# A change to a kernel

A Trainium2 kernel in raw Bass. Each change is traced through the code before it is run; then its result is given, and at the end why.

## The inputs

From the reference program:

~~~python
D_MODEL = 1024
BATCH = 1
SEQ = 256
DEPTH = 2
HEAD_DIM = 64
DIL_PATTERNS = ((128, 1), (512, 4), (2048, 16))
DIL_HEADS = 4
N_DIL_SUB = DIL_HEADS * len(DIL_PATTERNS)
DIL_QKV = N_DIL_SUB * HEAD_DIM
DIL_OUT = DIL_HEADS * HEAD_DIM
DIL_BLOCK = 64
WIN_HALF = 128
WIN_BLOCK = 128
WIN_Q = D_MODEL
WIN_Q_HEADS = WIN_Q // HEAD_DIM
WIN_KV_HEADS = 4
WIN_KV = WIN_KV_HEADS * HEAD_DIM
N_BRANCH = 2
SPLITS = (DIL_QKV, 2 * DIL_QKV, 3 * DIL_QKV,
          3 * DIL_QKV + WIN_Q, 3 * DIL_QKV + WIN_Q + WIN_KV, 3 * DIL_QKV + WIN_Q + 2 * WIN_KV)
IN_COLS = 3 * DIL_QKV + WIN_Q + 2 * WIN_KV + N_BRANCH * D_MODEL
N_EXPERTS = 16
CAPACITY_FACTOR = 2
D_EXPERT = 1024
RMS_EPS = 1e-6
NEG_INF = -1e30
N_MIXERS = 2
EPS = 1e-6
MEM_LEN = 256
MIX_WIDTH = D_MODEL
MEM_HEADS = 4
MEM_HEAD_DIM = 64
MEM_WIDTH = MEM_HEADS * MEM_HEAD_DIM
SEQ_WIDTH = MIX_WIDTH - MEM_WIDTH
A_HEAD_DIM = 64
A_HEADS = SEQ_WIDTH // A_HEAD_DIM
A_KV_RANK = 256
IDX_HEADS = 8
IDX_DIM = 64
Q_BLOCK = 128
def setup_inputs(seed=0):
    out = dict(first_inputs(seed))
    for name, value in second_inputs(seed + 1).items():
        if name != "x":
            out[name + "_2"] = value
    return out
def setup_inputs(seed=0):
    import zlib
    import numpy as np
    out = dict(_drawn_inputs(seed))
    spreads = {}
    factors = {'mem_norm_2': 8.0,
     'ffn_norm_2': 8.0,
     'a_kv_norm_2': 2.77,
     'b_conv_b_2': 9.134,
     'peer_u_2': 2.906,
     'b_d_skip_2': 3.565,
     'b_out_norm_2': 4.943}
    for name, (base, spread) in spreads.items():
        noise = np.random.default_rng([zlib.crc32(name.encode()), seed]).standard_normal(out[name].shape)
        drawn = base * np.exp(spread * noise) if base else spread * noise
        out[name] = __import__('jax').numpy.asarray(drawn.astype(out[name].dtype))
    for name, factor in factors.items():
        out[name] = (out[name] * factor).astype(out[name].dtype)
    return out
~~~

## The kernel

This version passes the check below. Parts that the changes do not touch are left out, as marked.

~~~python
from contextlib import ExitStack
import concourse.bass as bass
from concourse import mybir
F32 = mybir.dt.float32
U32 = mybir.dt.uint32
ALU = mybir.AluOpType
ACT = mybir.ActivationFunctionType
AX_X = mybir.AxisListType.X
P = 128
NEG = -1.0e30
LOW = -3.0e38
PF = {}
# ... lines 13 to 15 left out
    at = 0
# ... lines 17 to 22 left out
    at = 0
# ... lines 24 to 28 left out
    at = 0
# ... lines 30 to 53 left out
class Lane:
    def __init__(self, e, done, at, in_order):
        self.e, self.done, self.at, self.n, self.in_order, self.met = e, done, at, 0, in_order, {}
    def wait_ge(self, sem, value):
        if value > self.met.get(id(sem), 0):
            self.met[id(sem)] = value
            self.e.wait_ge(sem, value)
    def did(self, inst, *names):
        inst.then_inc(self.done, 1)
        self.n += 1
        for name in names:
            self.at.put(name, self.done, self.n)
        if self.in_order:
            self.wait_ge(self.done, self.n)
    def land(self, inst, sem, count, name=None):
        inst.then_inc(sem, 16)
        count[id(sem)] = count.get(id(sem), 0) + 16
        if name:
            self.at.put(name, sem, count[id(sem)])
class Ring:
    def __init__(self, n):
        self.order, self.held = list(range(n)), {}
    def take(self, name):
        k = self.order.pop(0)
        before, self.held[k] = self.held.get(k), name
        self.order.append(k)
        return k, before
    def keep(self, k):
# ... lines 82 to 87 stand in the diff
        def sb(name, shape, dt=F32):
            return ctx.enter_context(nc.sbuf_tensor(name, shape, dt))
        def sem(name):
            return ctx.enter_context(nc.semaphore(name))
        Y = sb("Y", [P, 2, 1024])
        HT = sb("HT", [P, 8, 256])
        wbuf = sb("wbuf", [P, 7, 4096])
# ... lines 95 to 99 left out
        ar = sb("ar", [P, 16384])
# ... lines 101 to 104 left out
        tensor_done, vector_done, scalar_done, pool_done = (sem(n) for n in (
            "tensor_done", "vector_done", "scalar_done", "pool_done"))
# ... lines 107 to 114 left out
        at = Marks()
        place, shape, in_spare = {}, {}, {}
# ... lines 117 to 119 left out
        def gain(name, c):
            return pf[:, PF[name][0] + c:PF[name][0] + c + 1]
        def B(name):
            a, b = PR[name]
            o = PR["kvn"][0]
            return bc[:, a - o:b - o]
        def small(a, n):
            return sm[:, a:a + n]
        def ps(job):
            return PS[place[job]]
        def two(a, n=None):
            return a.rearrange("p (k t) -> p k t", k=2)
# ... lines 132 to 134 left out
        def drain(steps):
            for _ in steps:
                pass
        TS4 = (0, 2, 4, 6)
        HALVES = [(i, h) for i in range(2) for h in range(2)]
        rdiag, rrow, rrow_eo = Y[:, 0, 0:256].rearrange("p (i t) -> p i t", i=2), Y[:, 0, 256:512], Y[:, 0, 512:768]
# ... lines 141 to 145 left out
        QK = arv(0, 5632, "p (c t) -> p c t", c=22)
        VA = arv(5632, 7168, "p (i n) -> p i n", i=2)
        VW = arv(7168, 7680, "p (i n) -> p i n", i=2)
        GT = arv(7680, 11776, "p (c t) -> p c t", c=16)
        OAT = arv(15622, 16134, "p (c t) -> p c t", c=2)
        OAE = OAT.rearrange("p c (t e) -> p c e t", e=2)
        OBT = arv(0, 2048, "p (c t) -> p c t", c=8)
        MT = arv(2048, 4096, "p (c t) -> p c t", c=8)
        tb_dil = [arv(11776 + 512 * k, 12288 + 512 * k) for k in range(3)]
        pb_dil = [arv(7680 + 1024 * k, 8704 + 1024 * k) for k in range(4)]
        HE = HT[:, :, :].rearrange("p c (t e) -> p c e t", e=2)
# ... lines 157 to 181 stand in the diff
            for s in range(4):
                local, *wide = heads = [4 * g + s for g in range(3)]
                pv = [(f"m{l}.oa{s // 2}", 64 * (s % 2), 0, 256, k, 0, VA[:, k, 64 * local:64 * local + 64], k == 0, False)
# ... lines 185 to 190 left out
                for i in range(2):
# ... lines 192 to 199 left out
                    us.append({
                        "scores": [(0, 0, 256, q[0], kk[0]), (1, 0, 128, q[1], kk[1][:, qs]), (1, 128, 128, q[2], kk[2][:, qs])],
# ... lines 202 to 208 stand in the diff
                    us[-1]["pv"] = [(*x, p) for both in zip(*pvs[s - 1:]) for x, p in zip(both, (s - 1, s))]
                    us[-1]["close"] = [f"m{l}.oa{s // 2}"]
            return us
        def win_units(l):
            mx = small(48, 32)
            us = []
            for kvp in range(2):
                for j in range(4):
                    for i in range(2):
# ... lines 218 to 232 left out
                        for k in range(2):
                            for r in range(2):
                                kv = 2 * kvp + r
                                pv.append((f"m{l}.ob{t}", 64 * r, 256 * (j % 2), 256, 2 * r + k, 0,
                                           VW[:, k, 64 * kv:64 * kv + 64], k == 0, k == 1, u // 2))
                        us.append({
# ... lines 239 to 245 stand in the diff
        PA = arv(0, 1024, "p (i n) -> p i n", i=2)
# ... lines 247 to 308 left out
                               "to": range(4), "nb": 4, "pair": hp, "i": i, "ni": tiles, "pv": pv if last else [],
# ... lines 310 to 388 left out
        def wtile(name):
            k, nk, n = shape[name]
            return wbuf[:, k, 0:nk * n].rearrange("p (k n) -> p k n", k=nk)
        def sync_program(S):
            count, tiles = {}, Ring(7)
            def load_parts(name, src, nk, n):
                k, before = tiles.take(name)
                if before:
                    S.wait_ge(*at[f"{before}.used"])
# ... lines 398 to 403 left out
            def table(name, src, n, k, before):
                if before:
                    S.wait_ge(*at[f"{before}.used"])
# ... lines 407 to 410 left out
            def mixer_tiles(l):
# ... lines 412 to 419 left out
                def dil_table(s):
                    table(f"m{l}.cd{s}", I["cd"][s], 768, s % 2, f"m{l}.cd{s - 2}" if s > 1 else f"m0.cw{2 + s}" if l else None)
                def win_table(t):
# ... lines 423 to 428 stand in the diff
                for s in range(2):
# ... lines 430 to 440 left out
                load(f"m{l}.wb1", I["w_branch_b"][l], 512, 8, 512)
# ... lines 442 to 447 stand in the diff
                         ("g", 5): (1, (m + "cw2.used", m + "cw3.used", m + "wb1.used")),
                         ("g", 6): (2, (m + "win.pv7", m + "mt3")),
# ... lines 450 to 486 left out
            for l in range(2):
                mixer_tiles(l)
                S.wait_ge(*at[f"m{l}.win.pv7"])
# ... lines 490 to 545 left out
        def tensor_program(T):
            banks = Ring(8)
            def take(job, keep=False):
                k, before = banks.take(job)
                if before:
                    T.wait_ge(*at[f"{before}.out"])
                place[job] = k
                if keep:
                    banks.keep(k)
                return PS[k]
            def release(job):
                banks.release(place[job])
            def mm(o, pairs):
                for n, (l, r) in enumerate(pairs):
                    m = T.e.matmul(o, l, r, start=(n == 0), stop=(n == len(pairs) - 1))
                return m
# ... lines 562 to 593 left out
            def proj_T(job, v, a, *names, rhs=HT):
                b = take(job)
                for k, pairs in chunks(v, a, rhs):
                    m = mm(b[:, 256 * k:256 * k + 256], pairs)
                T.did(m, job, *names)
            def proj_M(job, v, e, c0, n, *names):
                b = take(job)
                T.did(mm(b[:, 0:n], [(HE[:, c, e, :], v[:, c, c0:c0 + n]) for c in range(v.shape[1])]), job, *names)
            def proj_N(job, v, i, c0, n, *names, lhs=HT):
                b = take(job)
                T.did(mm(b[:, 0:n], [(lhs[:, c, 128 * i:128 * i + 128], v[:, c, c0:c0 + n])
                                     for c in range(v.shape[1])]), job, *names)
            def tile(name):
                T.wait_ge(*at[name])
                return wtile(name)
# ... lines 609 to 648 left out
            def raw(p, i, k, before, src=X):
                T.wait_ge(*at[before])
# ... lines 651 to 679 left out
            def residual(p, lhs, made, nxt):
                for half in range(2):
                    v = tile(f"{p}wo{half}")
                    for i in range(2):
                        b = take(f"{p}r{half}{i}")
                        for c in range(8):
                            T.wait_ge(*at[made[c]])
                            if (half, i, c) == (1, 1, 4):
                                for x, k in ((0, 0), (0, 1), (1, 0)):
# ... lines 689 to 696 stand in the diff
                    if job in ("q0", "q2"):
                        yield
                        continue
                    if job == "q4":
                        b = take(f"m{l}.q4")
                        for k in range(2):
                            for c in range(8):
                                if k == 0:
                                    scaled_pair(f"m{l}", c)
                                m = T.e.matmul(b[:, 256 * k:256 * k + 256], v[:, c, 128 * k:128 * k + 128], HE[:, c],
                                               start=(c == 0), stop=(c == 7))
# ... lines 708 to 737 stand in the diff
                for name in ("q20", "q18", "q16", "vw0", "vw1"):
                    T.wait_ge(*at[f"{p}{name}.out"])
                side = gates(l)
                for _ in attend(f"m{l}.win", with_bufs(win_units(l), tb_win, pb_win), 2):
                    next(side, None)
                drain(side)
# ... lines 744 to 746 left out
                for j in TS4:
# ... lines 748 to 757 stand in the diff
                for q in range(3):
# ... lines 759 to 773 left out
            def experts(l, extra):
# ... lines 775 to 872 left out
                drain(extra)
            given = {}
            def out_product(half, i, chunks, keep=False):
# ... lines 876 to 881 left out
                for c in todo:
                    T.wait_ge(*at["mm.o.out" if c > 5 else f"ma.os{c // 2}.out"])
# ... lines 884 to 1138 left out
            def stage(l, i, after, side, rate):
                acc = [take(f"acc{l}{i}.{n}", keep=True) for n in range(2)]
                routed[0] = False
                for q in range(4):
# ... lines 1143 to 1160 left out
                    drain(nxt)
                drain(side)
# ... lines 1163 to 1177 left out
        def vector_program(V):
            def copy(o, i, *names):
                V.did(V.e.tensor_copy(o, i), *names)
            def tt(o, a, b, op, *names):
                V.did(V.e.tensor_tensor(o, a, b, op), *names)
            def ts(o, i, s1, s2, op0, op1, *names):
                if op1 is None:
                    V.did(V.e.tensor_scalar(o, i, s1, None, op0), *names)
                else:
                    V.did(V.e.tensor_scalar(o, i, s1, s2, op0, op1), *names)
            def stt(o, i, s, i1, op0, op1, *names):
                V.did(V.e.scalar_tensor_tensor(out=o, in0=i, scalar=s, in1=i1, op0=op0, op1=op1), *names)
            def red(o, i, op, *names):
                V.did(V.e.tensor_reduce(o, i, AX_X, op), *names)
# ... lines 1192 to 1233 left out
            def first_mixer_norm(l):
# ... lines 1235 to 1241 left out
                copy(rrow, ps(p + ".rr")[:, 0:256])
# ... lines 1243 to 1255 stand in the diff
                      f"{p}.ss{i}{h}")
            def evac(job, dst, scale=1.0):
                V.wait_ge(*at[job])
                src = ps(job)[:, 0:512] if len(dst.shape) == 3 else ps(job)[:, 0:dst.shape[1]]
                src = two(src) if len(dst.shape) == 3 else src
                if scale == 1.0:
                    copy(dst, src, job + ".out")
                else:
                    ts(dst, src, scale, None, ALU.mult, None, job + ".out")
            def attend(p, units, lag, nt, after=None):
                for k in range(len(units) + lag + 1):
                    yield
                    if k < len(units):
                        u = units[k]
                        if k >= nt:
                            V.wait_ge(*at[f"{p}.t{k - nt}.{4 * ((len(units[k - nt]['blk']) - 1) // 4)}"])
                        if "sink" in u:
                            copy(u["tb"][:, 256:514:257], u["sink"])
                        for gi, g in enumerate(u["soft"]):
                            for n, (bi, c0, w, tab, col0) in enumerate(g["parts"]):
# ... lines 1276 to 1281 left out
                                dst = u["tb"][:, col0:col0 + w]
                                if len(tab.shape) == 3:
                                    src, dst = two(src), two(dst)
                                V.did(V.e.tensor_tensor_reduce(dst, src, tab, 1.0, g["m"] if n else LOW, ALU.add, ALU.max,
# ... lines 1286 to 1294 stand in the diff
                        recip(u["den"], u["den"])
                        for gi, g in enumerate(u["soft"]):
# ... lines 1297 to 1300 left out
                    if 0 <= j < len(units):
                        u, nb = units[j], len(units[j]["blk"])
                        for c in range(0, nb, 4):
                            if (j + c // 4) % 2 == 0:
                                job, m = f"{p}.t{j}.{c}", min(4, nb - c)
                                V.wait_ge(*at[job])
                                if u["before"] >= 0:
                                    V.wait_ge(*at[f"{p}.pv{u['before']}"])
# ... lines 1309 to 1316 left out
            def residual(p, nxt, gname):
                V.wait_ge(*at[nxt + ".wr"])
                tt(wr, wr, pf[:, PF[gname][0]:PF[gname][0] + 8].unsqueeze(2).to_broadcast([P, 8, 16]), ALU.mult, nxt + ".wrg")
                for half in range(2):
                    for i in range(2):
                        V.wait_ge(*at[f"{p}r{half}{i}"])
                        x = half_of(X, i, half)
                        tt(x, x, ps(f"{p}r{half}{i}")[:, :], ALU.add, f"{p}r{half}{i}.out")
                        if (half, i) == (1, 0):
# ... lines 1326 to 1328 left out
                            scaled(nxt, 0)
# ... lines 1330 to 1352 stand in the diff
                        copy(OAE[:, 0, :, :], two(ps(f"{p}oa0")[:, 0:256]), f"{p}oa0.out")
# ... lines 1354 to 1360 stand in the diff
                V.wait_ge(*at[f"m{l}.dil.pv3"])
                def heads_b(j):
                    m = j // 4
                    if j % 4 == 3 and m % 2 == 0:
                        V.wait_ge(*at[f"{p}ob{m}"])
                        copy(OBT[:, 2 * m:2 * m + 2, :], two(ps(f"{p}ob{m}")[:, :]), f"{p}ob{m}.out")
                side = gates(l)
                for n, _ in enumerate(attend(f"m{l}.win", with_bufs(win_units(l), tb_win, pb_win), 2, 3, heads_b)):
# ... lines 1369 to 1383 stand in the diff
                for q in range(3):
# ... lines 1385 to 1400 left out
            def experts(l, extra):
# ... lines 1402 to 1442 left out
                V.wait_ge(*at[f"{p}g0.w5.used"])
# ... lines 1444 to 1481 left out
                drain(extra)
# ... lines 1483 to 1821 left out
            def stage(l, i, after, side, rate):
                routed[0] = False
                for q in range(4):
# ... lines 1825 to 1838 left out
                    drain(nxt)
                drain(side)
# ... lines 1841 to 1880 left out
        def scalar_program(A):
            count = {}
            def copy(o, i, *names):
                A.did(A.e.copy(o, i), *names)
            def act(o, i, f, *names, **kw):
                A.did(A.e.activation(o, i, f, **kw), *names)
# ... lines 1887 to 1924 left out
            def evac(job, dst, scale=1.0):
                A.wait_ge(*at[job])
                src = ps(job)[:, 0:512] if len(dst.shape) == 3 else ps(job)[:, 0:dst.shape[1]]
                src = two(src) if len(dst.shape) == 3 else src
                if scale == 1.0:
                    copy(dst, src, job + ".out")
                else:
                    act(dst, src, ACT.Copy, job + ".out", scale=scale)
            def attend(p, units, lag, nt, after=None):
                for k in range(len(units) + lag + 1):
                    yield
                    if k < len(units):
                        u = units[k]
                        A.wait_ge(*at[f"{p}.nm{k}"])
                        if k >= nt:
                            A.wait_ge(*at[f"{p}.t{k - nt}.{4 * ((len(units[k - nt]['blk']) - 1) // 4)}"])
                        for gi, g in enumerate(u["soft"]):
                            a0, n = g["cols"]
                            bi, c0, _, tab, _ = g["parts"][0]
                            names = [f"{p}.e{k}"] if gi + 1 == len(u["soft"]) else []
                            if tab is None:
                                act(u["tb"][:, a0:a0 + n], ps(f"{p}.s{k}.{bi}")[:, c0:c0 + n], ACT.Exp,
# ... lines 1947 to 1953 stand in the diff
                        for c in range(0, nb, 4):
                            if (j + c // 4) % 2:
                                job, m = f"{p}.t{j}.{c}", min(4, nb - c)
                                A.wait_ge(*at[job])
                                if u["before"] >= 0:
                                    A.wait_ge(*at[f"{p}.pv{u['before']}"])
# ... lines 1960 to 1969 stand in the diff
                for i, h in HALVES if l else HALVES[2:]:
                    if (i, h) == (1, 0):
                        gained_part(f"m{l}", f"norm_mix{l}", 0, 1)
# ... lines 1973 to 1983 stand in the diff
                A.wait_ge(*at[f"{p}oa1"])
                copy(OAE[:, 1, :, :], two(ps(f"{p}oa1")[:, 0:256]), f"{p}oa1.out")
                def heads_b(j):
                    m = j // 4
# ... lines 1988 to 1997 stand in the diff
                        A.wait_ge(*at[f"zd{q - 1}"])
# ... lines 1999 to 2018 left out
            def experts(l, extra):
# ... lines 2020 to 2053 left out
                drain(extra)
# ... lines 2055 to 2107 left out
            def prep_both():
                for half in range(2):
                    A.wait_ge(*at[f"ma.r{half}0.out"])
# ... lines 2111 to 2117 left out
                for half in range(2):
                    A.wait_ge(*at[f"ma.r{half}1.out"])
# ... lines 2120 to 2237 left out
            def route(l, i, q):
# ... lines 2239 to 2243 left out
                if before:
                    A.wait_ge(*at[before + ".ss"])
# ... lines 2246 to 2272 left out
            def stage(l, i, after, side, rate):
                before = {(0, 1): "00", (1, 0): "01", (1, 1): "10"}
                routed[0] = False
                for q in range(4):
# ... lines 2277 to 2280 left out
                    for j in range(32 * q, 32 * q + 32):
# ... lines 2282 to 2291 left out
                        elif (l, i) in before:
                            A.wait_ge(*at[f"dm{before[l, i]}.{124 + j}"])
# ... lines 2294 to 2300 left out
                    drain(nxt)
                drain(side)
# ... lines 2303 to 2329 left out
        def pool_program(G):
            count, rows = {}, Ring(10)
            rows.held = dict(enumerate(shape["rows"]))
# ... lines 2333 to 2338 stand in the diff
            def gather(l, i):
                for j in range(128):
                    if (l, i) == (0, 0) and j in (0, 16):
                        G.wait_ge(*at[f"rt000.ix{j // 16}"])
                    elif j % 32 == 0:
                        G.wait_ge(*at[f"rt{l}{i}{j // 32}.ix"])
                    name = f"g{l}{i}.{j}"
                    k, before = rows.take(name)
                    G.wait_ge(*at[f"{before}.used"])
# ... lines 2348 to 2351 left out
                    if (l, i, j) == (0, 0, 0):
                        power("p0.ms1", "p0.r1", rstd2[:, 1:2], rstd2[:, 1:2])
# ... lines 2354 to 2359 stand in the diff
            for i in range(2):
                power(f"fin.ms{i}", f"fin.r{i}", small(12 + i, 1), small(14 + i, 1))
            power("mc.ms", "mc.r", rstd2, rstd2)
            for x in range(24):
                    h, i = x // 4 * 2 + x % 2, x // 2 % 2
                    w = 128 + 128 * i
                    G.wait_ge(*at["ma.bh"])
                    G.wait_ge(*at[f"ma.mask{i}"])
                    if x > 3:
                        G.wait_ge(*at[f"ma.bm{x - 4}.used"])
# ... lines 2370 to 2376 left out
        def with_bufs(units, tbuf, pbuf):
            for k, u in enumerate(units):
                u["tb"], u["pb"], u["before"] = tbuf[k % len(tbuf)], pbuf[u["pair"] % len(pbuf)], u["pair"] - len(pbuf)
            return units
# ... lines 2381 to 2383 left out
        at.counting = False
# ... lines 2385 to 2395 left out
        def _(e):
            vector_program(Lane(e, vector_done, at, True))
        @block.tensor
        def _(e):
            tensor_program(Lane(e, tensor_done, at, False))
def _constants():
# ... lines 2402 to 2405 left out
    ad = np.abs(dist).astype(f)
    def slopes(n):
        return (2.0 ** (-8.0 * np.arange(1, n + 1) / n)).astype(f)
    sd, sw = slopes(12), slopes(16)
    even = np.concatenate([np.arange(0, 256, 2), np.arange(1, 256, 2)])
    apart = even[:, None] - even[None, :]
    masks = [np.abs(apart) <= 64, apart % 4 == 0, apart % 16 == 0]
# ... lines 2413 to 2419 stand in the diff
                cd[s, :, 384 + 128 * g:512 + 128 * g] = t[:128, :128]
# ... lines 2421 to 2427 stand in the diff
    bucket = np.where(n < 16, n, np.minimum(large, 31))
    oh = (bucket[None, :] == np.arange(32)[:, None]).astype(f)
# ... lines 2430 to 2456 left out
        return np.concatenate(parts, axis=1)
# ... lines 2458 to 2461 left out
    order = [h ^ 1 if h > 3 else h for h in range(12)]
# ... lines 2463 to 2465 left out
    wb = g["w_branch_b"].reshape(2, 2, 2, 4, 64, 1024).transpose(0, 1, 3, 2, 4, 5)
# ... lines 2467 to 2500 left out
    arrays, I = {}, {}
    for name, v in _arrays(inputs).items():
        arrays[f"in_{name}"] = v
        I[name] = nc.dram_tensor(f"in_{name}", v.shape, mybir.dt.from_np(v.dtype), kind="ExternalInput").ap()
# ... lines 2505 to 2508 left out
~~~

## The check

Each version is built for the chip and then run in the instruction-level simulator with its race detector on. The run must end, and the outputs must be finite and agree with the reference within bounds. A version can fail by a data race, a semaphore race, a deadlock, NaN or inf, wrong values, a read of memory that it has not written, or a refusal by the build. The simulator fills memory that was never written with NaN and refuses most reads of bytes that still belong to an earlier tile. The race detector takes semaphore waits and drains, with what follows from them, as order. Queue order serves between TensorE's matmuls and transposes, except in the row-tile case below; on another engine it does not order a compute instruction's write after an earlier compute instruction's read, whatever the distance. It also counts as data races, when nothing orders them, two engines on one PSUM bank and 32-partition quadrant, reads included; two matmuls from different row tiles of one tiling mode into one bank and quadrant; and two Pool instructions in which different Q7 cores both read or both write the same 16 partitions, the cores being counted from each operand's start partition. A wait on an engine's compute instruction covers its earlier compute instructions. Most reads of SBUF or PSUM bytes last written under another tensor's name are refused, padding included.

## Change 1, to the kernel above

~~~diff
--- before.py
+++ after.py
@@ -82,6 +82,8 @@
         self.order.remove(k)
     def release(self, k):
         self.order.append(k)
+    def release_ahead(self, k, n):
+        self.order.insert(len(self.order) - n, k)
 def program(nc, I, out):
     ctx = ExitStack()
     with ctx:
@@ -157,25 +159,53 @@
         tb_win = [arv(14080 + 514 * k, 14594 + 514 * k) for k in range(3)]
         pb_win = [arv(11776, 12800), arv(12800, 13824)]
         den_dil = small(32, 8)
-        nm_win, den_win, ns_win = small(80, 32), small(112, 32), small(144, 16)
+        nm_win, den_win, ns_win, sink8 = small(80, 32), small(112, 32), small(144, 16), small(328, 16)
         def mixer_jobs():
             jobs = []
             for j in range(3):
                 for a in (0, 2):
                     c = 4 * j + a
-                    jobs.append((f"q{c}", j, "E", a, QK[:, c:c + 2, :], 0.125 if c < 6 else 1.0))
-            for i in range(2):
-                jobs.append((f"va{i}", 3, "M", (i, 0, 512), VA[:, i, 0:512], 1.0))
-            for i in range(2):
-                jobs.append((f"vb{i}", 4, "M", (i, 0, 256), VA[:, i, 512:768], 1.0))
+                    jobs.append((f"q{c}", j, "E", a, QK[:, c:c + 2, :]))
+            for c, w, a in ((0, 3, 0), (2, 3, 2), (4, 4, 0)):
+                jobs.append((f"va{c}", w, "M", a, VA[:, :, 128 * c:128 * c + 256]))
             for j in range(2):
                 for a in (0, 2):
                     c = 12 + 4 * j + a
-                    jobs.append((f"q{c}", 5 + j, "T", a, QK[:, c:c + 2, :], 0.125))
-            jobs.append(("q20", 7, "T", 0, QK[:, 20:22, :], 1.0))
+                    jobs.append((f"q{c}", 5 + j, "T", a, QK[:, c:c + 2, :]))
+            jobs.append(("q20", 7, "T", 0, QK[:, 20:22, :]))
             for i in range(2):
-                jobs.append((f"vw{i}", 7, "N", (i, 256, 256), VW[:, i, :], 1.0))
+                jobs.append((f"vw{i}", 7, "N", (i, 256, 256), VW[:, i, :]))
             return jobs
+        def seven(l):
+            jobs = [(job, f"w{w}", a) for job, w, kind, a, _ in mixer_jobs()[3:] if kind != "N"]
+            jobs += [(f"g{c}", f"w{8 + c // 4}", c % 4) for c in range(0, 16, 2)]
+            return jobs + [(f"yb{4 * half + j}", f"wb{half}", j) for half in range(2) for j in (0, 2)]
+        def seven_dst(job):
+            if job in gate_jobs:
+                v = GT[:, int(job[1:]):int(job[1:]) + 2, :].rearrange("p n (t e) -> p n e t", e=2)
+                return lambda n, e: v[:, n, e, :]
+            if job in branch_jobs:
+                n0 = branch_jobs.index(job) % 2
+                v = two(ar[:, 11776 + 512 * n0:12288 + 512 * n0])
+                return lambda n, e: v[:, n, 128 * e:128 * e + 128]
+            kind, v = {x[0]: (x[2], x[4]) for x in mixer_jobs()}[job]
+            if kind == "M":
+                return lambda n, e: v[:, e, 128 * n:128 * n + 128]
+            if kind == "T":
+                v = v.rearrange("p n (t e) -> p n e t", e=2)
+                return lambda n, e: v[:, n, e, :]
+            return lambda n, e: v[:, n, 128 * e:128 * e + 128]
+        gate_jobs = [f"g{c}" for c in range(0, 16, 2)]
+        branch_jobs = [f"yb{j}" for j in TS4]
+        def sums_of(l, k):
+            t = shape[f"m{l}.sum{k // 2}"][0]
+            return wbuf[:, t, 2048 * (k % 2):2048 * (k % 2) + 2048].rearrange("p (j c n) -> p j c n", j=4, c=4)
+        def quarters(v, a):
+            return [[v[:, 4 * k:4 * k + 4, 128 * (a + n):128 * (a + n) + 128] for k in range(2)] for n in range(2)]
+        def token_quarters(job):
+            if job in branch_jobs:
+                return [[OBT[:, 4 * k:4 * k + 4, 128 * e:128 * e + 128] for e in range(2)] for k in range(2)]
+            return [[HE[:, 4 * k:4 * k + 4, e, :] for e in range(2)] for k in range(2)]
         def dil_units(l):
             mx, nm = small(16, 8), small(24, 8)
             us, pvs = [], []
@@ -202,7 +232,7 @@
                         "soft": [{"m": mx[:, n:n + 1], "nm": nm[:, n:n + 1], "den": den_dil[:, n:n + 1],
                                   "parts": [(0, 0, 256, tab[:, 256 * i:256 * i + 256], 0), (1, 0, 256, tab[:, 512:768], 256)],
                                   "cols": (0, 512), "tab": f"m{l}.cd{s}", "over": f"m{l}.cd{s}.used" if i else None}],
-                        "m": mx[:, n:n + 1], "nm": nm[:, n:n + 1], "den": den_dil[:, n:n + 1],
+                        "m": mx[:, n:n + 1], "nm": nm[:, n:n + 1], "den": den_dil[:, n:n + 1], "scale": 0.125,
                         "blk": [128 * b for b in range(4)], "to": range(4), "nb": 4, "pair": s, "i": i, "ni": 2,
                         "pv": [], "close": []})
                 if s % 2:
@@ -239,7 +269,7 @@
                             "scores": scores, "soft": soft, "den": den_win[:, 2 * u:2 * u + 2],
                             "m": mx[:, 2 * u:2 * u + 2], "nm": nm_win[:, 2 * u:2 * u + 2],
                             "nsink": ns_win[:, 8 * kvp + j:8 * kvp + j + 5:4],
-                            "sink": B(f"sink{l}")[:, 8 * kvp + j:8 * kvp + j + 5:4],
+                            "sink": sink8[:, 8 * kvp + j:8 * kvp + j + 5:4], "scale": 0.125,
                             "blk": [0, 128, 257, 385], "to": range(4), "nb": 4, "pair": u // 2, "i": i, "ni": 2,
                             "pv": pv if i else [], "close": [f"m{l}.ob{t}"] if i and j % 2 else []})
             return us
@@ -423,6 +453,11 @@
                     table(f"m{l}.cw{t}", I["cw"][t], 1536, t % 2, f"m{l}.cw{t - 2}" if t > 1 else f"m{l}.cd{t + 2}")
                 for j in range(5):
                     tile_of(j)
+                    if j == 1:
+                        for x in range(2):
+                            k, before = tiles.take(f"m{l}.sum{x}")
+                            tiles.keep(k)
+                            shape[f"m{l}.sum{x}"] = (k, before)
                     if (l, j) == (0, 1):
                         S.land(S.e.dma_start(bc[:, :], I["pr"][0:1, PR["kvn"][0]:PR["all"][1]].to_broadcast([P, 324])),
                                landed["rows"], count, "rows")
@@ -442,6 +477,8 @@
                 win_table(3)
                 for h in range(2):
                     load(f"m{l}.wo{h}", I["w_out"][l], 512 * h, 8, 512)
+                for x in range(2):
+                    tiles.release_ahead(shape[f"m{l}.sum{x}"][0], 2)
             def expert_tiles(l):
                 m = f"m{l}."
                 aside = {("g", 2): (0, (m + "win.pv7", m + "ya0.out")),
@@ -689,8 +726,54 @@
                                     raw(nxt, x, k, f"{p}r{k}{x}.out")
                             m = T.e.matmul(b[:, :], lhs[:, c, 128 * i:128 * i + 128], v[:, c, :], start=(c == 0), stop=(c == 7))
                         T.did(m, f"{p}r{half}{i}", *([f"{p}wo{half}.used"] if i else []))
-            def project(l, jobs):
-                for n, (job, w, kind, x, _, _) in enumerate(jobs):
+            def part_one(l, job, w, a, keep=False):
+                p = f"m{l}.{job}"
+                v = quarters(tile(f"m{l}.{w}"), a)
+                h = token_quarters(job)
+                s, t = sums_of(l, seven_at(l, job) % 3), sums_of(l, 3)
+                b = take(p, keep)
+                T.wait_ge(*at[f"m{l}.{'to' if job in branch_jobs else 'ts'}"])
+                T.did(product(job, b[:, 0:128], v[0][0], h[0][0], True), p + ".first")
+                T.wait_ge(*at[p + ".sum"])
+                product(job, b[:, 384:512], s[:, 1], t[:, 1])
+                product(job, b[:, 256:384], s[:, 2], t[:, 2])
+                T.did(product(job, b[:, 128:256], s[:, 0], t[:, 0]), p + ".one")
+            def part_two(l, job, w, a, *names, keep=False):
+                p = f"m{l}.{job}"
+                v = quarters(wtile(f"m{l}.{w}"), a)
+                h = token_quarters(job)
+                s, t = sums_of(l, seven_at(l, job) % 3), sums_of(l, 3)
+                b = ps(p)
+                T.wait_ge(*at[p + ".mid"])
+                product(job, b[:, 0:128], v[0][1], h[1][0])
+                product(job, b[:, 256:384], v[1][1], t[:, 3])
+                T.did(product(job, b[:, 128:256], s[:, 3], h[1][1]), p, p + ".ps", *names)
+                if keep:
+                    release(p)
+            def product(job, o, w, h, start=False):
+                for c in range(4):
+                    l, r = (h, w) if job[0:2] == "va" else (w, h)
+                    m = T.e.matmul(o, l[:, c, :], r[:, c, :], start=(start and c == 0), stop=(c == 3), skip_group_check=True)
+                return m
+            def seven_at(l, job):
+                return [x[0] for x in seven(l)].index(job)
+            def project(l, jobs, lag):
+                late = None
+                for n, (job, w, kind, x, _) in enumerate(jobs):
+                    done = [f"m{l}.w{w}.used"] if n + 1 == len(jobs) or jobs[n + 1][1] != w else []
+                    if kind != "N" and job not in ("q0", "q2", "q4"):
+                        before, late = late, (l, job, f"w{w}", x, *done)
+                        if lag:
+                            part_one(*late[:4])
+                        if before:
+                            part_two(*before, keep=not lag)
+                        if not lag:
+                            part_one(*late[:4], keep=True)
+                        yield
+                        continue
+                    if late:
+                        part_two(*late, keep=not lag)
+                        late = None
                     v = tile(f"m{l}.w{w}")
                     if job == "q0":
                         two_unscaled(f"m{l}", (f"m{l}.q0", f"m{l}.q2"), v, HE, f"m{l}.w0.used")
@@ -708,30 +791,26 @@
                         T.did(m, f"m{l}.q4")
                         yield
                         continue
-                    done = [f"m{l}.w{w}.used"] if n + 1 == len(jobs) or jobs[n + 1][1] != w else []
-                    if kind in "TE":
-                        proj_T(f"m{l}.{job}", v, x, *done, rhs=HE if kind == "E" else HT)
-                    elif kind == "M":
-                        proj_M(f"m{l}.{job}", v, *x, *done)
-                    else:
-                        proj_N(f"m{l}.{job}", v, *x, *done)
-                    yield
+                    proj_N(f"m{l}.{job}", v, *x, *done)
+                    yield
+                if late:
+                    part_two(*late, keep=not lag)
             def gates(l):
-                for c in range(16):
-                    v = tile(f"m{l}.w{8 + c // 4}")
-                    b = take(f"m{l}.g{c}")
-                    T.did(mm(b[:, 0:256], [(v[:, d, 128 * (c % 4):128 * (c % 4) + 128], HT[:, d, :]) for d in range(8)]),
-                          f"m{l}.g{c}", *([f"m{l}.w{8 + c // 4}.used"] if c % 4 == 3 else []))
+                for c in range(0, 16, 2):
+                    unit = (l, f"g{c}", f"w{8 + c // 4}", c % 4)
+                    part_one(*unit, keep=True)
+                    yield
+                    part_two(*unit, *([f"m{l}.w{8 + c // 4}.used"] if c % 4 else []), keep=True)
                     yield
             def mixer(l):
                 p = f"m{l}."
                 for i, k in HALVES:
                     raw(f"m{l}", i, k, f"x0.y3.{i}{k}.out" if l else f"x{i}")
                 jobs = mixer_jobs()
-                drain(project(l, jobs[:10]))
-                T.wait_ge(*at[p + "vb1.out"])
-                T.wait_ge(*at[p + "vb0.out"])
-                side = project(l, jobs[10:])
+                drain(project(l, jobs[:9], True))
+                for c in TS4[:3]:
+                    T.wait_ge(*at[f"{p}va{c}.out"])
+                side = project(l, jobs[9:], False)
                 for _ in attend(f"m{l}.dil", with_bufs(dil_units(l), tb_dil, pb_dil), 2):
                     next(side, None)
                 drain(side)
@@ -748,10 +827,14 @@
                     proj_T(f"{p}ya{j}", v, j, *([p + "wa.used"] if j == 6 else []), rhs=OAT)
                 for m in range(4):
                     T.wait_ge(*at[f"{p}ob{m}.out"])
-                for half in range(2):
-                    v = tile(f"{p}wb{half}")
-                    for j in (0, 2):
-                        proj_T(f"{p}yb{4 * half + j}", v, j, *([f"{p}wb{half}.used"] if j else []), rhs=OBT)
+                units = [(l, f"yb{4 * half + j}", f"wb{half}", j, *([f"{p}wb{half}.used"] if j else []))
+                         for half in range(2) for j in (0, 2)]
+                units[3] += (f"{p}sum0.used", f"{p}sum1.used")
+                part_one(*units[0][:4])
+                for n in range(1, 4):
+                    part_one(*units[n][:4])
+                    part_two(*units[n - 1])
+                part_two(*units[3])
                 residual(p, MT, [f"{p}mt{c // 2}" for c in range(8)], f"x{l}")
             def rel_tables():
                 T.wait_ge(*at["rel.in"])
@@ -1243,13 +1326,16 @@
                 copy(rrow_eo.rearrange("p (e t) -> p e t", e=2), ps(p + ".rr")[:, 0:256].rearrange("p (t e) -> p e t", e=2),
                      p + ".rr.out")
                 V.wait_ge(*at[p + ".q0"])
-                stt(QK[:, 0:2, :], two(ps(p + ".q0")[:, :]), 0.125, rrow_eo.unsqueeze(1).to_broadcast([P, 2, 256]),
+                stt(QK[:, 0:2, :], two(ps(p + ".q0")[:, :]), 1.0, rrow_eo.unsqueeze(1).to_broadcast([P, 2, 256]),
                     ALU.mult, ALU.mult, p + ".q0.out")
                 scale_turned(p)
                 for k in range(2):
                     V.wait_ge(*at[f"{p}.q2.{k}"])
-                    stt(QK[:, 2 + k, :], ps(f"{p}.q2.{k}")[:, 0:256], 0.125, rrow_eo, ALU.mult, ALU.mult,
+                    stt(QK[:, 2 + k, :], ps(f"{p}.q2.{k}")[:, 0:256], 1.0, rrow_eo, ALU.mult, ALU.mult,
                         f"{p}.q2.{k}.out", *([p + ".q2.out"] if k else []))
+                if shape[p + ".sum1"][1]:
+                    V.wait_ge(*at[shape[p + ".sum1"][1] + ".used"])
+                token_sums(l, token_quarters("q6"), p + ".ts")
             def square(p, i, h):
                 x = half_of(X, i, h)
                 V.did(V.e.tensor_tensor_reduce(arv(15104, 15616), x, x, 1.0, 0.0, ALU.mult, ALU.add, sums[:, i, h:h + 1]),
@@ -1286,9 +1372,9 @@
                                                                g["m"]), f"{p}.s{k}.{bi}.out",
                                       *([g["over"]] if n + 1 == len(g["parts"]) and g.get("over") else []))
                         if "sink" in u:
-                            stt(u["nm"], u["m"], -1.0, u["nsink"], ALU.mult, ALU.min, f"{p}.nm{k}")
+                            stt(u["nm"], u["m"], -u["scale"], u["nsink"], ALU.mult, ALU.min, f"{p}.nm{k}")
                         else:
-                            ts(u["nm"], u["m"], -1.0, None, ALU.mult, None, f"{p}.nm{k}")
+                            ts(u["nm"], u["m"], -u.get("scale", 1.0), None, ALU.mult, None, f"{p}.nm{k}")
                     if 0 <= k - 1 < len(units):
                         u = units[k - 1]
                         V.wait_ge(*at[f"{p}.e{k - 1}"])
@@ -1330,23 +1416,62 @@
                             untouched(nxt, 1, 0)
                 untouched(nxt, 1, 1)
                 mean_b(nxt, 1)
-            def projected(l, jobs):
-                for n, (job, _, _, _, dst, scale) in enumerate(jobs):
-                    if n % 2 and job != "q2":
-                        evac(f"m{l}.{job}", dst, scale)
-                    yield
+            kept = {}
+            def middle(l, job):
+                p, dst = f"m{l}.{job}", seven_dst(job)
+                kept[job] = u = Y[:, 1, 128 * (len(kept) % 2):128 * (len(kept) % 2) + 128]
+                t = Y[:, 1, 256:384]
+                V.wait_ge(*at[p + ".first"])
+                copy(u, ps(p)[:, 0:128])
+                V.wait_ge(*at[p + ".one"])
+                tt(u, ps(p)[:, 384:512], u, ALU.add)
+                tt(t, ps(p)[:, 256:384], u, ALU.add)
+                tt(dst(1, 1), ps(p)[:, 128:256], t, ALU.add, p + ".mid")
+            def ending(l, job):
+                p, dst = f"m{l}.{job}", seven_dst(job)
+                V.wait_ge(*at[p])
+                tt(dst(0, 1), ps(p)[:, 128:256], kept[job], ALU.add)
+                tt(dst(1, 0), ps(p)[:, 256:384], kept[job], ALU.add, p + ".v")
+            def token_sums(l, h, mark):
+                t = sums_of(l, 3)
+                tt(t[:, 0], h[0][1], h[0][0], ALU.subtract)
+                tt(t[:, 1], h[1][1], t[:, 0], ALU.subtract)
+                tt(t[:, 2], h[1][1], h[0][1], ALU.subtract)
+                tt(t[:, 3], h[1][0], t[:, 1], ALU.subtract, mark)
+            def projected(l, jobs, lag):
+                late = None
+                for n, (job, _, kind, _, dst) in enumerate(jobs):
+                    if kind != "N" and job not in ("q0", "q2", "q4"):
+                        before, late = late, job
+                        if lag:
+                            middle(l, job)
+                        if before:
+                            ending(l, before)
+                        if not lag:
+                            middle(l, job)
+                        yield
+                        continue
+                    if late:
+                        ending(l, late)
+                        late = None
+                    if job == "vw0":
+                        evac(f"m{l}.{job}", dst)
+                    yield
+                if late:
+                    ending(l, late)
             def gates(l):
-                for c in range(16):
-                    job = f"m{l}.g{c}"
-                    V.wait_ge(*at[job])
-                    ts(GT[:, c, :], ps(job)[:, 0:256], gain(f"bgate{l}", c), None, ALU.add, None, job + ".out")
+                for c in range(0, 16, 2):
+                    middle(l, f"g{c}")
+                    yield
+                    ending(l, f"g{c}")
                     yield
             def mixer(l):
                 p = f"m{l}."
                 jobs = mixer_jobs()
-                drain(projected(l, jobs[:10]))
+                drain(projected(l, jobs[:9], True))
                 V.wait_ge(*at["rows"])
                 ts(ns_win, B(f"sink{l}"), -1.0, None, ALU.mult, None)
+                ts(sink8, B(f"sink{l}"), 8.0, None, ALU.mult, None)
                 def heads_a(j):
                     if j == 3:
                         V.wait_ge(*at[f"{p}oa0"])
@@ -1354,7 +1479,7 @@
                 side = iter(())
                 for n, _ in enumerate(attend(f"m{l}.dil", with_bufs(dil_units(l), tb_dil, pb_dil), 2, 3, heads_a)):
                     if n == 0:
-                        side = projected(l, jobs[10:])
+                        side = projected(l, jobs[9:], False)
                     else:
                         next(side, None)
                 drain(side)
@@ -1369,15 +1494,23 @@
                     if n:
                         next(side, None)
                 drain(side)
+                for m in (1, 3):
+                    V.wait_ge(*at[f"{p}ob{m}.out"])
+                V.wait_ge(*at[f"{p}g14"])
+                token_sums(l, token_quarters("yb0"), p + "to")
                 for j in TS4:
                     V.wait_ge(*at[f"{p}sg{j // 4}"])
                     V.wait_ge(*at[f"{p}ya{j}"])
                     tt(MT[:, j:j + 2, :], two(ps(f"{p}ya{j}")[:, :]), GT[:, j:j + 2, :], ALU.mult, f"{p}ya{j}.out")
+                middle(l, "yb0")
                 for n, j in enumerate(TS4):
+                    if n < 3:
+                        middle(l, f"yb{j + 2}")
+                    ending(l, f"yb{j}")
                     V.wait_ge(*at[f"{p}sg{2 + j // 4}"])
-                    V.wait_ge(*at[f"{p}yb{j}"])
+                    V.wait_ge(*at[f"{p}yb{j}.out"])
                     tmp = two(ar[:, 11776 + 512 * (n % 2):12288 + 512 * (n % 2)])
-                    tt(tmp, two(ps(f"{p}yb{j}")[:, :]), GT[:, 8 + j:10 + j, :], ALU.mult, f"{p}yb{j}.out")
+                    tt(tmp, tmp, GT[:, 8 + j:10 + j, :], ALU.mult)
                     tt(MT[:, j:j + 2, :], MT[:, j:j + 2, :], tmp, ALU.add, f"{p}mt{n}")
                 residual(p, f"x{l}", f"norm_ffn{l}")
             def rel_tables():
@@ -1947,7 +2080,7 @@
                                     f"{p}.s{k}.{bi}.out", *names, bias=g["nm"], accum_out=g["den"])
                             else:
                                 act(u["tb"][:, a0:a0 + n], u["tb"][:, a0:a0 + n], ACT.Exp, *names,
-                                    bias=g["nm"], accum_out=g["den"])
+                                    bias=g["nm"], scale=u.get("scale", 1.0), accum_out=g["den"])
                     j = k - lag
                     if 0 <= j < len(units):
                         u, nb = units[j], len(units[j]["blk"])
@@ -1960,10 +2093,31 @@
                                 copy(turned_to(u, c, m), ps(job)[:, 0:128 * m].rearrange("p (k n) -> p k n", k=m), job + ".out")
                     if j >= 1 and after is not None:
                         after(j - 1)
+            def ending(l, job):
+                p = f"m{l}.{job}"
+                A.wait_ge(*at[p + ".v"])
+                copy(seven_dst(job)(0, 0), ps(p)[:, 0:128], p + ".out")
             def projected(l, jobs):
-                for n, (job, _, _, _, dst, scale) in enumerate(jobs):
-                    if n % 2 == 0 and job != "q0":
-                        evac(f"m{l}.{job}", dst, scale)
+                late = None
+                for n, (job, _, kind, _, dst) in enumerate(jobs):
+                    if kind != "N" and job not in ("q0", "q2", "q4"):
+                        before, late = late, job
+                        if before:
+                            ending(l, before)
+                        yield
+                        continue
+                    if late:
+                        ending(l, late)
+                        late = None
+                    if job in ("q4", "vw1"):
+                        evac(f"m{l}.{job}", dst)
+                    yield
+                if late:
+                    ending(l, late)
+            def gates(l):
+                for c in range(0, 16, 2):
+                    yield
+                    ending(l, f"g{c}")
                     yield
             def mixer(l):
                 p = f"m{l}."
@@ -1973,11 +2127,11 @@
                     A.wait_ge(*at[f"x0.y3.{i}{h}.out" if l else "x1"])
                     square(f"m{l}", i, h)
                 jobs = mixer_jobs()
-                drain(projected(l, jobs[:10]))
+                drain(projected(l, jobs[:9]))
                 side = iter(())
                 for n, _ in enumerate(attend(f"m{l}.dil", with_bufs(dil_units(l), tb_dil, pb_dil), 2, 3)):
                     if n == 0:
-                        side = projected(l, jobs[10:])
+                        side = projected(l, jobs[9:])
                     else:
                         next(side, None)
                 drain(side)
@@ -1988,10 +2142,16 @@
                     if j % 4 == 3 and m % 2:
                         A.wait_ge(*at[f"{p}ob{m}"])
                         copy(OBT[:, 2 * m:2 * m + 2, :], two(ps(f"{p}ob{m}")[:, :]), f"{p}ob{m}.out")
-                drain(attend(f"m{l}.win", with_bufs(win_units(l), tb_win, pb_win), 2, 3, heads_b))
-                for k in range(4):
-                    A.wait_ge(*at[f"{p}g{4 * k + 3}.out"])
-                    act(GT[:, 4 * k:4 * k + 4, :], GT[:, 4 * k:4 * k + 4, :], ACT.Sigmoid, f"{p}sg{k}")
+                side = gates(l)
+                for n, _ in enumerate(attend(f"m{l}.win", with_bufs(win_units(l), tb_win, pb_win), 2, 3, heads_b)):
+                    if n:
+                        next(side, None)
+                drain(side)
+                for c in range(16):
+                    act(GT[:, c, :], GT[:, c, :], ACT.Sigmoid, *([f"{p}sg{c // 4}"] if c % 4 == 3 else []),
+                        bias=gain(f"bgate{l}", c))
+                for j in TS4:
+                    ending(l, f"yb{j}")
             def rel_tables():
                 for q in range(3):
                     if q:
@@ -2333,6 +2493,21 @@
             def power(mean, root, src, dst):
                 G.wait_ge(*at[mean])
                 G.did(G.e.tensor_tensor(dst, src, C("nhalf")[:, 0:src.shape[1]], ALU.pow), root)
+            def weight_sums(l):
+                jobs = seven(l)
+                for n, (job, w, a) in enumerate(jobs):
+                    p = f"m{l}.{job}"
+                    held = shape[f"m{l}.sum{n // 2}"][1] if n < 3 else None
+                    if held:
+                        G.wait_ge(*at[held + ".used"])
+                    if n > 2:
+                        G.wait_ge(*at[f"m{l}.{jobs[n - 3][0]}.ps"])
+                    G.wait_ge(*at[f"m{l}.{w}"])
+                    v, s = quarters(wtile(f"m{l}.{w}"), a), sums_of(l, n % 3)
+                    G.did(G.e.tensor_tensor(s[:, 0], v[1][0], v[1][1], ALU.add))
+                    G.did(G.e.tensor_tensor(s[:, 1], s[:, 0], v[0][0], ALU.subtract))
+                    G.did(G.e.tensor_tensor(s[:, 2], v[0][0], v[1][0], ALU.subtract))
+                    G.did(G.e.tensor_tensor(s[:, 3], v[0][1], s[:, 1], ALU.subtract), p + ".sum")
             def powers(p, cols=rstd2):
                 for i in range(2):
                     power(f"{p}.ms{i}", f"{p}.r{i}", cols[:, i:i + 1], cols[:, i:i + 1])
@@ -2354,6 +2529,7 @@
             G.wait_ge(*at["consts"])
             for l in range(2):
                 powers(f"m{l}")
+                weight_sums(l)
                 powers(f"x{l}")
             powers("mem")
             powers("ma")
@@ -2413,7 +2589,7 @@
     cd = np.zeros((4, 128, 768), f)
     for s in range(4):
         for g in range(3):
-            t = np.where(masks[g], -sd[4 * g + s] * np.abs(apart).astype(f), f(NEG))
+            t = np.where(masks[g], -8 * sd[4 * g + s] * np.abs(apart).astype(f), f(NEG))
             if g == 0:
                 cd[s, :, 0:256], cd[s, :, 256:512] = t[:128], t[128:]
             else:
@@ -2421,7 +2597,7 @@
     cw = np.zeros((4, 128, 4, 384), f)
     for h in range(16):
         kvp, r, j = h // 8, h // 4 % 2, h % 4
-        cw[2 * kvp + j // 2, :, 2 * (j % 2) + r] = np.where(ad <= 128, -sw[h] * ad, f(NEG))
+        cw[2 * kvp + j // 2, :, 2 * (j % 2) + r] = np.where(ad <= 128, -8 * sw[h] * ad, f(NEG))
     n = np.maximum(255 - np.arange(511), 0)
     nf = np.maximum(n, 16).astype(f)
     large = 16 + (np.log(nf / 16) / f(np.log(8.0)) * 16).astype(np.int32)
~~~

### Trace

**Step 1. Hunks.**
- `Ring.release_ahead` reinserts a slot n places from the end.
- `sink8` takes `sm` columns 328 to 343. `mixer_jobs` drops its scales and merges the V projections into va0, va2, va4. New helpers are `seven`, `seven_dst`, `sums_of`, `quarters` and `token_quarters`.
- Units gain `scale` 0.125, and `sink` now reads `sink8`.
- Sync takes and keeps two `wbuf` slots, `sum0` and `sum1`, after tile 1. It releases them after the `wo` loads.
- Tensor gains `part_one`, `part_two` and `product`. These put seven products into one 512-column bank, with marks `.first`, `.one`, the job name and `.ps`.
- Vector gains `middle`, `ending`, `token_sums` and scratch `Y[:, 1, 0:384]`.
- Scalar copies quarter (0,0) and applies the gate bias inside the sigmoid.
- Pool gains `weight_sums`.
- Constants `cd` and `cw` are multiplied by 8.

**Step 2. Algebra.** Let A = v[n][k] and B = h[k][e].
- Pool makes s0 = A21+A22, s1 = s0−A11, s2 = A11−A21, s3 = A12−s1.
- Vector makes t0 = B12−B11, t1 = B22−t0, t2 = B22−B12, t3 = B21−t1.
- The bank holds P1 at 0:128, s0t0 at 128:256, s2t2 at 256:384 and s1t1 at 384:512.
- `middle` forms u = P1+s1t1, then t = u+s2t2, then dst(1,1) = t+s0t0. That is the Winograd C22.
- `part_two` adds A12B21 to 0:128, A22t3 to 256:384 and s3B22 to 128:256. `ending` adds u to the last two. All four quarters are right on paper.

**Step 3. Accumulation bits.** Only `start and c == 0` of the first product starts a group, and it clears the bits of the whole bank. The other three quarters then overwrite at c=0 and add from c=1. The Trainium skill (PSUM page) states this rule and allows disjoint columns. `part_two` never starts a group, so it adds onto set bits. The values hold.

**Step 4. Scale.** Scores are now eight times larger. The tables and `sink8` carry 8, `nm` uses `-u["scale"]`, and Exp has `scale=0.125`. The printed softmax without a table is the `tab is None` branch, which has no scale. The printed dil soft part has a table. The win soft lists are partly left out, so that branch cannot be judged.

**Step 5. Weight and sum slots.**
- Pool jobs n=0 and n=1 use sum0, and n=2 uses sum1. Each waits on the former holder's `.used`.
- Job n=3 waits for `va0.ps`, job n=4 for `va2.ps`, and the last in the same way. Tensor reads s3 last, in `part_two`, which posts `.ps`.
- The t block sits in the second half of sum1. Vector waits for that slot's former `.used` before writing it. The second `token_sums` waits `g14`, the last gate product, and tensor waits for `to`. These are ordered.

**Step 6. Deadlock.** With lag:
- Tensor runs one(va0), one(va2), two(va0), one(va4), two(va2), two(va4).
- Vector runs mid(va0), mid(va2), end(va0), mid(va4), end(va2), end(va4).
- two(va0) needs only mid(va0), and end(va0) needs two(va0).
- Pool's first three sums need no `.ps`.

No cycle appears. Without lag, two(before) precedes one(next) on tensor and ending precedes middle on vector. That also advances.

**Step 7. Is the bank free of two engines at once?** Tensor in `part_one` runs:

`T.did(product(job, b[:, 0:128], ...), p + ".first")`
`T.wait_ge(*at[p + ".sum"])`
`product(job, b[:, 384:512], s[:, 1], t[:, 1])`

Vector in `middle` runs:

`V.wait_ge(*at[p + ".first"])`
`copy(u, ps(p)[:, 0:128])`
`V.wait_ge(*at[p + ".one"])`

Both use the same bank b on all 128 partitions. `.first` orders P1 before the copy. What orders the copy against the matmul into 384:512? The only wait in between is `.sum`, which Pool posts.

Pool's own waits are the slot's `.used`, `.ps` of the job three earlier, and the weight load. None follows from this job's Vector copy. For va0, the first trip, Pool waits only for the load and possibly a former tile, so `.sum` may be posted before `.first`. Tensor then issues s1t1 while Vector reads columns 0:128.

The columns are disjoint, yet the stated check counts two engines on one bank and quadrant as a race, reads included. The PSUM page of the Trainium skill says disjoint columns still collide. The copy's completion first reaches tensor through `.mid`, which is awaited in `part_two`, after all three products. The pair is unordered.

A middle trip (g6) and the last (yb6) have the same pattern. For g6, Pool waits only for `g0.ps`, which gives no order with the copy of g6.

**Step 8. Rest of the bank's traffic.** Vector's three adds follow `.one`, and `part_two` waits `.mid`. Vector's `ending` waits for the job name, and scalar waits for `.v`. The next holder of the bank waits for `.out`. Only the early copy is loose.

**Step 9. Scratch slots.** `kept[job] = u = Y[:, 1, 128 * (len(kept) % 2):...]` evaluates the length before insertion.
- In layer 0 the lengths are 0, 1, 2 and so on, so the slots alternate.
- `kept` is created once in `vector_program` and never emptied. The distinct jobs are 3 va, 5 q, 8 gates and 4 yb, which is 20.
- In layer 1 every key exists, the length stays 20, and every job takes slot 0.
- There mid(va0) writes u, mid(va2) overwrites it, and end(va0) adds va2's u. C12 and C21 of va0 are then wrong, and likewise for va2 and for yb0, yb2, yb4. Jobs without lag end before the next middle and are unharmed.

This is a second fault, of finite wrong values, in layer 1 only.

**Step 10. Remaining operands.** Each Vector add takes one PSUM input and one SBUF input. Pool touches SBUF only. Its s0, then s1 chain stays within each core's own partitions, and all operands start at partition 0. Lane ordering for Pool is set in left-out code. `seven_dst` for yb writes `ar` 11776 onward, the former `tmp` area, after win has ended. Other users of `Y[:, 1]` are left out.

**Step 11. Weighing.** The unordered copy and matmul on one bank occurs from the first va job of layer 0 on, and depends on no values. The slot reuse in layer 1 would show only at the output comparison. The race is met first, so the forecast is a data race by PSUM bank conflict, with wrong values behind it.

Verdict before the run: it fails with a data race (chance of passing: 4 in 100).

### Result

The version failed with a data race.

~~~text
PsumBankConflict: PSUM bank conflict (core 0): DVE READ(ps1) and the earlier PE WRITE(ps1) both use PSUM bank 1, partitions 0-31, and nothing orders them: the earlier instruction is PE instruction #80 and engine DVE is only synchronized with PE instructions through #70.
Prior Instruction I-15408 :  PE Matmult out=[dt.float32@ps1_set+128:[[512, 128], [1, 128]]] in=[dt.float32@wbuf_set+14464:[[28672, 128], [1, 128]], dt.float32@wbuf_set+8320:[[28672, 128], [1, 128]]] start_tensor_calc=False stop_tensor_calc=False tile_size=(128, 128) tile_position=(0, 0) 
Current Instruction I-8894 : DVE TensorCopy wait:S[tensor_done]>=12 out=[dt.float32@Y_set+1024:[[2048, 128], [1, 128]]] in=[dt.float32@ps1_set:[[512, 128], [1, 128]]]  update:S[vector_done]++1
~~~

## Trying a fix

Step 7 found it. DVE's `copy(u, ps(p)[:, 0:128])`, synchronized through PE #70, meets PE #80 at `ps1_set+128`: the `s[:, 0]`, `t[:, 0]` product, c=1. Waiting for `.one` first orders all three products. The patch also mends step 9's `kept` slots, keyed without the layer.

~~~diff
--- before.py
+++ after.py
@@ -1420,9 +1420,8 @@
             def middle(l, job):
                 p, dst = f"m{l}.{job}", seven_dst(job)
-                kept[job] = u = Y[:, 1, 128 * (len(kept) % 2):128 * (len(kept) % 2) + 128]
+                kept[l, job] = u = Y[:, 1, 128 * (len(kept) % 2):128 * (len(kept) % 2) + 128]
                 t = Y[:, 1, 256:384]
-                V.wait_ge(*at[p + ".first"])
+                V.wait_ge(*at[p + ".one"])
                 copy(u, ps(p)[:, 0:128])
-                V.wait_ge(*at[p + ".one"])
                 tt(u, ps(p)[:, 384:512], u, ALU.add)
                 tt(t, ps(p)[:, 256:384], u, ALU.add)
@@ -1431,6 +1430,6 @@
                 p, dst = f"m{l}.{job}", seven_dst(job)
                 V.wait_ge(*at[p])
-                tt(dst(0, 1), ps(p)[:, 128:256], kept[job], ALU.add)
-                tt(dst(1, 0), ps(p)[:, 256:384], kept[job], ALU.add, p + ".v")
+                tt(dst(0, 1), ps(p)[:, 128:256], kept[l, job], ALU.add)
+                tt(dst(1, 0), ps(p)[:, 256:384], kept[l, job], ALU.add, p + ".v")
             def token_sums(l, h, mark):
                 t = sums_of(l, 3)
~~~

After `.one` tensor leaves the bank alone until `.mid`, so the copy and the three adds have it to themselves. Vector already waited for `.one` next, so no new cycle arises. Layer 1 starts at length 20 and its slots alternate. The risk left is a fault hidden behind the first one: other users of `Y[:, 1]`, the left-out win soft lists, ordering of the shared slots, or rounding against the bounds. Chance of passing: 66 in 100.

The patched version passed the check.

The run confirms that the bank is free of the race with both edits in; neither edit was tested alone, and the patched version was not run on a chip. The patch cures the fault and gives up only the copy's overlap with the later products. `.first` is still posted, but no printed line waits for it. "Layer 1 starts at length 20" is false: 23 keys stand there, so q6 takes slot 1.

## Why change 1 failed

The deciding rule, given by the check and the message, is that two engines may not use one bank and quadrant unordered, disjoint columns included. Pool's `.sum` gives no such order, since Pool does not wait for that job's copy before it posts the mark. Before the change, `evac` waited for the finished job.

The Trainium skill (PSUM page) measures such overlaps as PSUM_COLLISION with wrong reads, so a chip run is exposed to harm (not run).

The trace in hindsight. The forecast was right; step 7 decided it, and the message shows a later product of the same group.
- False in steps 7 and 11: "For va0, the first trip" and "the first va job". `mixer_jobs()[3:]` begins at q6.
- False in step 6: the lagged run starts at q6, q8, q10, not "one(va0)"; there is still no cycle.
- False in step 5: "Job n=3 waits for `va0.ps`" should be `q6.ps`, and n=4 waits for `q8.ps`.
- False in step 9: "5 q" and "20" should be 8 q and 23, so layer 1 sticks to slot 1, not "slot 0". The overwrite stands (no run showed it), starting with q6; the patched version removes it with `kept[l, job]`.
- Too broad in step 1: only the unmasked entries of `cd` and `cw` are multiplied by 8, and the masked ones stay `NEG`. Step 7's "only for `g0.ps`" for g6 does not mention the `w9` load, for which Pool has already waited at g4 (`Lane.wait_ge` drops the repeated wait); that gives no order with the copy either.

Step 4 left the win lists open, and step 10 Pool's lane ordering and `Y[:, 1]`; the patched version passed with all three as they were.

To carry over. When a change lets one engine read part of a PSUM bank while a matmul group still has other columns of it to write, look for a wait that orders every later matmul into that bank and quadrant against the read; a later matmul's wait on a third engine's mark does not do so unless that mark is itself ordered after the read.
